# A change to a kernel

A Trainium2 kernel in Tile for eight cores. Each change is traced through the code before it is run; then its result is given, and at the end why.

## The inputs

From the reference program:

~~~python
D_MODEL = 2048
BATCH = 1
SEQ = 512
DEPTH = 2
HEAD_DIM = 128
GRID_W = 64
NA_HEADS = 6
NA_WIN_H = 8
NA_WIN_W = 16
DN_HEADS = 6
DN_CONV = 5
DN_CHUNK = 64
MEM_HEADS = 4
MEM_LEN = 256
DIFF_HEADS = 6
DIFF_VDIM = 2 * HEAD_DIM
Q_BLOCK = 128
ROPE_THETA = 10000.0
EPS = 1e-6
N_EVEN = (DEPTH + 1) // 2
N_ODD = DEPTH // 2
NA_W = NA_HEADS * HEAD_DIM
DN_W = DN_HEADS * HEAD_DIM
MEM_W = MEM_HEADS * HEAD_DIM
DIFF_W = DIFF_HEADS * DIFF_VDIM
MIX_W = NA_W + DN_W + MEM_W
EVEN_IN = 4 * NA_W + 4 * DN_W + 4 * DN_HEADS + 2 * MEM_W
ODD_IN = 4 * DIFF_W + 2 * MEM_W
kernel_name = 'hybrid_grid_encoder_block'
_drawn_inputs = setup_float32
def setup_float32(seed: int = 0) -> dict:
    key = jax.random.key(0)
    keys = iter(jax.random.split(key, 40))
    def nrm(shape, scale):
        return jax.random.normal(next(keys), shape, jnp.float32) * scale
    def gain(shape):
        return 1.0 + nrm(shape, 0.05)
    D = D_MODEL
    return {
        'x': nrm((BATCH, SEQ, D), 1.0),
        'mem': nrm((BATCH, MEM_LEN, D), 1.0),
        'mem_norm_g': gain((D,)),
        'e_ln_g': gain((N_EVEN, D)),
        'e_w_in': nrm((N_EVEN, D, EVEN_IN), D ** -0.5),
        'e_w_mem_kv': nrm((N_EVEN, D, 2 * MEM_W), D ** -0.5),
        'e_w_out': nrm((N_EVEN, MIX_W, D), MIX_W ** -0.5),
        'na_q_norm': gain((N_EVEN, HEAD_DIM)),
        'na_k_norm': gain((N_EVEN, HEAD_DIM)),
        'na_rpb': nrm((N_EVEN, NA_HEADS, 2 * NA_WIN_H - 1, 2 * NA_WIN_W - 1), 0.1),
        'dn_conv_w': nrm((N_EVEN, DN_CONV, 3 * DN_W), DN_CONV ** -0.5),
        'dn_a_log': jnp.log(jax.random.uniform(next(keys), (N_EVEN, 2, DN_HEADS), jnp.float32, 1.0, 16.0)),
        'dn_dt_bias': nrm((N_EVEN, 2, DN_HEADS), 0.1),
        'dn_out_norm': gain((N_EVEN, HEAD_DIM)),
        'e_mem_q_norm': gain((N_EVEN, HEAD_DIM)),
        'e_mem_k_norm': gain((N_EVEN, HEAD_DIM)),
        'o_ln_g': gain((N_ODD, D)),
        'o_w_in': nrm((N_ODD, D, ODD_IN), D ** -0.5),
        'o_w_mem_kv': nrm((N_ODD, D, 2 * MEM_W), D ** -0.5),
        'o_w_out': nrm((N_ODD, MIX_W, D), MIX_W ** -0.5),
        'df_q_norm': gain((N_ODD, HEAD_DIM)),
        'df_k_norm': gain((N_ODD, HEAD_DIM)),
        'df_lambda': nrm((N_ODD, 4, HEAD_DIM), 0.1),
        'df_subln': gain((N_ODD, DIFF_VDIM)),
        'o_mem_q_norm': gain((N_ODD, HEAD_DIM)),
        'o_mem_k_norm': gain((N_ODD, HEAD_DIM)),
    }
def setup_float32(seed=0):
    import zlib
    import numpy as np
    out = dict(_drawn_inputs(seed))
    spreads = {}
    factors = {'mem_norm_g': 8.0,
     'na_q_norm': 8.0,
     'na_k_norm': 8.0,
     'na_rpb': 8.0,
     'dn_dt_bias': 8.0,
     'dn_out_norm': 2.832,
     'e_mem_q_norm': 8.0,
     'e_mem_k_norm': 8.0,
     'df_q_norm': 3.924,
     'df_k_norm': 3.598,
     'df_subln': 12.436,
     'o_mem_q_norm': 8.0,
     'o_mem_k_norm': 8.0}
    for name, (base, spread) in spreads.items():
        noise = np.random.default_rng([zlib.crc32(name.encode()), seed]).standard_normal(out[name].shape)
        drawn = base * np.exp(spread * noise) if base else spread * noise
        out[name] = __import__('jax').numpy.asarray(drawn.astype(out[name].dtype))
    for name, factor in factors.items():
        out[name] = (out[name] * factor).astype(out[name].dtype)
    return out
def setup_inputs():
    return {k: jnp.asarray(v).astype(jnp.bfloat16) for k, v in setup_float32(0).items()}
~~~

## The kernel

This version passes the check below. Parts that the changes do not touch are left out, as marked.

~~~python
import math
import numpy as np
import ml_dtypes
import concourse.bass as bass
from concourse import mybir
BF = mybir.dt.bfloat16
F32 = mybir.dt.float32
HF = mybir.dt.float16
AF = mybir.ActivationFunctionType
OP = mybir.AluOpType
AX = mybir.AxisListType
EPS = 1e-6
D, T, HD = 2048, 512, 128
NEG = -1e30
SC = HD ** -0.5
LAM_INIT = 0.8 - 0.6 * math.exp(-0.3 * 1)
ET_ = mybir.EngineType
ORD = {ET_.PE, ET_.DVE, ET_.Activation}
CORES = ("core_a", "core_b", "hbm")
def input_shard_spec():
    return {"e_w_out": (None, None, CORES), "o_w_out": (None, None, CORES)}
def _consts():
# ... lines 23 to 63 left out
class _Order:
    def __init__(self):
        self.t = 0.0
        self.ev = {}
    def set(self, name, lat=0.0):
        self.ev[name] = self.t + lat
    def run(self, gens):
        q = [[g, r, None] for g, r in gens]
        while q:
            pick, best = None, None
            for e in q:
                r = e[1]
                if e[2] is not None:
                    if e[2] not in self.ev:
                        continue
                    r = max(r, self.ev[e[2]])
                if r <= self.t:
                    pick = e
                    break
                if best is None or r < best[0]:
                    best = (r, e)
            if pick is None:
                self.t, pick = best
            pick[2] = None
            try:
                y = next(pick[0])
            except StopIteration:
                q.remove(pick)
                continue
            if isinstance(y, str):
                pick[2] = y
            else:
                self.t += y[0]
                pick[1] = self.t + y[1]
def kernel(tc, ins, outs):
    nc = tc.nc
    out = outs[0] if isinstance(outs, (list, tuple)) else outs
    PE, V, A, G, SP = nc.tensor, nc.vector, nc.scalar, nc.gpsimd, nc.sync
    C = _consts()
# ... lines 103 to 108 left out
    d_coh = nc.inline_tensor(C["coh"], name="c_coh")
    pid = nc.partition_id()
    x, mem = ins["x"][0], ins["mem"][0]
    def kview(w):
        return w.rearrange("(k p) n -> p k n", p=128)
    w0 = kview(ins["e_w_in"][0])
# ... lines 115 to 119 left out
    with es:
        cp = es.enter_context(tc.sbuf_pool(name="cp", bufs=1))
        wk = es.enter_context(tc.sbuf_pool(name="wk", bufs=2))
        ps = es.enter_context(tc.psum_pool(name="ps", bufs=8))
        NB = {"ps": 2, "pj": 2, "iv": 4}
        def psf(tag="ps", shape=(128, 512), dt=F32):
            return ps.tile(list(shape), dt, name="pst_" + tag, tag=tag, bufs=NB[tag])
        def pst16(tag="ps"):
            return psf(tag, (128, 1024), HF)
        xr = cp.tile([128, 4, D], BF, name="xr")
        hx = cp.tile([128, 8, 2 * T + 8], HF, name="hx")
        W2 = cp.tile([128, 16, 4, 256], BF, name="W2")
        mixall = cp.tile([128, 8, 2, T], HF, name="mixall")
        hT2 = hx
        mine2 = cp.tile([128, 2 * T + 8], HF, name="mine2")
        mine = mine2[:, 0:2 * T].rearrange("p (a f) -> p a f", a=2)
        x1b = cp.tile([128, 2, T], HF, name="x1b")
        xown = cp.tile([128, 4, 256], BF, name="xown")
        oall = hx[:].bitcast(BF).rearrange("p r f -> p (r f)")[:, 0:8192].rearrange("p (t r f) -> p t r f", t=4, r=8)
        Wo = [xr[:, 2 * i:2 * i + 2, :].rearrange("p b d -> p (b d)").rearrange("p (k f) -> p k f", k=16) for i in range(2)]
        cbf = cp.tile([128, C["cbf"].shape[1]], BF, name="cbf")
        cmk = cp.tile([128, 512], BF, name="cmk")
        chf = cp.tile([128, C["chf"].shape[1]], HF, name="chf")
        cid = cp.tile([128, 128], BF, name="cid")
        idf = cp.tile([128, 128], F32, name="idf")
        uf = cp.tile([128, 4, 128], F32, name="uf")
        sel = cp.tile([128, 6], F32, name="sel")
        rowsE = cp.tile([16, 128], BF, name="rowsE")
        rowsA = cp.tile([37, 128], BF, name="rowsA")
        rowsB = cp.tile([11, 128], BF, name="rowsB")
        coh = cp.tile([62, 191], BF, name="coh")
        rp = cp.tile([16, 62], BF, name="rp")
        cols = cp.tile([128, 64], F32, name="cols")
        identb = cid[:]
        msk = cmk[:].rearrange("p (m i) -> p m i", m=4)
        lvm = cbf[:, 0:1792].rearrange("p (l d i) -> p l d i", l=7, d=2)
        cmask = cbf[:, 1792:1856]
        perm, cosT, sinT = chf[:, 0:128], chf[:, 128:640], chf[:, 640:1152]
        identh = cp.tile([128, 128], HF, name="identh")
# ... lines 159 to 161 left out
        abv = cp.tile([128, 2, 12], BF, name="abv")
        V.memset(rp[:], 0.0)
        SP.dma_start(out=cid[:], in_=d_cid[:, :])
        for cb in range(4):
            SP.dma_start(out=xr[:, :, cb * 512:(cb + 1) * 512], in_=xb[:, :, cb * 512:(cb + 1) * 512])
        A.dma_start(out=rowsE[:], in_=ins["e_ln_g"][0].rearrange("(k p) -> k p", p=128))
        R = {"e_ln": 0}
        def row(eng, tile, base, name, ap, n, cnt=[16]):
            R[name] = cnt[0]
            eng.dma_start(out=tile[cnt[0] - base:cnt[0] - base + n, :], in_=ap)
            cnt[0] += n
# ... lines 173 to 176 left out
        for nm in ["na_q_norm", "na_k_norm", "dn_out_norm", "e_mem_q_norm", "e_mem_k_norm", "o_mem_k_norm"]:
# ... lines 178 to 184 left out
        for nm in ["df_q_norm", "df_k_norm", "o_mem_q_norm"]:
# ... lines 186 to 189 left out
        ones = cp.tile([128, 128], BF, name="ones")
        V.memset(ones[:], 1.0)
        epsT = cp.tile([128, 1], F32, name="epsT")
        V.memset(epsT[:], EPS)
        lnsc = cp.tile([128, 1], F32, name="lnsc")
# ... lines 195 to 198 left out
        tp = psf("ps", (128, 1024), BF)
        PE.transpose(tp[:, :16], rowsE[:, :], identb[:16, :16])
        V.tensor_copy(cols[:, 0:16], tp[:, :16])
        def col(name, k=0):
            return cols[:, R[name] + k:R[name] + k + 1]
        def H2(k):
            return hx[:, k // 2, (k % 2) * T:(k % 2 + 1) * T]
        TAGS = ["iv", "ps", "iv", "pj"]
        ssx = cp.tile([128, 2, 4], F32, name="ssx")
        def sumsq(xt, ss, tb, hf, n, eng):
            junk = wk.tile([128, n], BF, name="junk", tag="PT")
            src = xt[:, tb, hf * n:(hf + 1) * n]
            if eng is A:
                A.activation(junk[:], src, AF.Square, accum_out=ss[:, hf, tb:tb + 1])
            else:
                V.scalar_tensor_tensor(out=junk[:], in0=src, scalar=1.0, in1=src, op0=OP.mult, op1=OP.mult, accum_out=ss[:, hf, tb:tb + 1])
        def xpose(xt, k, nb):
            p = psf(TAGS[k % 4], (128, 1024), BF)
            for b in range(nb):
                PE.transpose(p[:, b * 128:(b + 1) * 128], xt[:, b, k * 128:(k + 1) * 128], identb)
            return p[:, :nb * 128]
        def rowcol(ss, nb, nm):
            rc_ = cp.tile([128, nb], F32, name="rc" + nm)
            V.tensor_tensor(out=rc_[:], in0=ss[:, 0, :], in1=ss[:, 1, :], op=OP.add)
            A.activation(rc_[:], rc_[:], AF.Ln, scale=1.0 / D, bias=epsT[:])
            A.activation(rc_[:], rc_[:], AF.Exp, scale=-0.5)
            rcb = wk.tile([128, 4, 128], F32, name="rcb", tag="f32", bufs=6)
            V.tensor_copy(rcb[:, :nb, :], rc_[:].unsqueeze(2).to_broadcast([128, nb, 128]))
            pr = psf("iv")
            for tb in range(nb):
                PE.matmul(pr[:, tb * 128:(tb + 1) * 128], lhsT=rcb[:, tb, :], rhs=idf[:], start=(tb == 0), stop=(tb == nb - 1))
            Rb_ = cp.tile([128, nb * 128], F32, name="Rb" + nm)
            A.copy(Rb_[:], pr[:, :nb * 128])
            return rc_, Rb_
        for cb in range(4):
            for k in range(cb * 4, cb * 4 + 4):
                p = xpose(xr, k, 4)
                if k % 2:
                    A.activation(H2(k), p, AF.Copy, scale=col("e_ln", k))
                else:
                    V.tensor_scalar(out=H2(k), in0=p, scalar1=col("e_ln", k), scalar2=None, op0=OP.mult)
            if cb % 2:
                for tb in range(4):
                    sumsq(xr, ssx, tb, cb // 2, D // 2, A if tb % 2 else V)
        tp = psf("ps", (128, 1024), BF)
        PE.transpose(tp[:, :37], rowsA[:, :], identb[:37, :37])
        V.tensor_copy(cols[:, 16:53], tp[:, :37])
        rcx, Rbx = rowcol(ssx, 4, "x")
        def proj(wslice, hs, n=T, tag="pj"):
            p = psf(tag)
            m = 16 * len(hs)
            for i in range(m):
                PE.matmul(p[:, :n], lhsT=wslice(i % 16), rhs=hs[i // 16](i % 16), start=(i == 0), stop=(i == m - 1))
                if i % 4 == 3:
                    yield (0.9 * n / T, 0)
            return p
        def rms_bc(srcs, n, count, bias_exp=None, dt=F32, w=0, sqeng=None):
            sqs_ = []
            for s in srcs:
                sq = wk.tile([128, T], BF, name="sq", bufs=3)
# ... lines 259 to 265 left out
            l = wk.tile([128, T], F32, name="lnt", tag="f32", bufs=6)
            A.activation(l[:, :n], p[:, :n], AF.Ln, scale=1.0 / count, bias=epsT[:])
            r = wk.tile([128, T], dt, name="rbc", tag="f32", bufs=6) if dt == F32 else wk.tile([128, T], dt, name="rbcb", bufs=1)
# ... lines 269 to 273 left out
        def silu_to(dst, src, gain=None):
            e = wk.tile([128, T], F32, name="sge", tag="f32", bufs=6)
            A.activation(e[:], src, AF.Exp, scale=-1.0)
            A.activation(e[:], e[:], AF.Ln, bias=1.0)
            A.activation(e[:], e[:], AF.Exp, scale=-1.0)
            V.scalar_tensor_tensor(out=dst, in0=src, scalar=(1.0 if gain is None else gain), in1=e[:], op0=OP.mult, op1=OP.mult)
        def scaled(p, Rb_, n=T):
            y = wk.tile([128, T], F32, name="dy", tag="f32", bufs=6)
            V.tensor_tensor(out=y[:, :n], in0=p[:, :n], in1=Rb_[:, :n], op=OP.mult)
            return y
        def gate(dst, wslice, hs, Rb_, gain=None):
            p = yield from proj(wslice, hs)
            y = scaled(p, Rb_)
            silu_to(dst, y[:], gain)
        def softmax(sp, n, dst, mul=None):
            m = wk.tile([128, 1], F32, name="smm", bufs=4)
            V.tensor_reduce(out=m[:], in_=sp, axis=AX.X, op=OP.max, negate=True)
            e = wk.tile([128, T], HF, name="sme", bufs=3)
            s = wk.tile([128, 1], F32, name="sms", bufs=4)
            A.activation(e[:, :n], sp, AF.Exp, bias=m[:], accum_out=s[:])
            V.reciprocal(s[:], s[:])
            if mul is not None:
                V.tensor_tensor(out=s[:], in0=s[:], in1=mul, op=OP.mult)
            if dst is not None:
                V.tensor_scalar(out=dst, in0=e[:, :n], scalar1=s[:], scalar2=None, op0=OP.mult)
            return e, s
        def qknorm(wslice, hs, Rb_, gcol, dst, n=T):
            p = yield from proj(wslice, hs, n)
            y = scaled(p, Rb_, n)
            r = yield from rms_bc([y[:, :n]], n, HD, w=0.8)
            V.scalar_tensor_tensor(out=dst, in0=y[:, :n], scalar=gcol, in1=r[:, :n], op0=OP.mult, op1=OP.mult)
        gs = cp.tile([128, 3], F32, name="gs")
        for i, nm in enumerate(["na_q_norm", "e_mem_q_norm"]):
            V.tensor_scalar(out=gs[:, i:i + 1], in0=col(nm), scalar1=SC, scalar2=None, op0=OP.mult)
        def transpose_probs(Pt, nkb, PT, qb):
            p = pst16()
            for kb in range(nkb):
                PE.transpose(p[:, kb * 128:(kb + 1) * 128], Pt[:, kb * 128:(kb + 1) * 128], ident)
            src = p[:, :nkb * 128].rearrange("p (k q) -> p k q", k=nkb)
            if qb % 2:
                A.copy(PT[:, :nkb, qb * 128:(qb + 1) * 128], src)
            else:
                V.tensor_copy(PT[:, :nkb, qb * 128:(qb + 1) * 128], src)
        def mem_kv(ly, mTs, rm, Rm, Wk, Wv, KT, Vm):
            kn = ["e_mem_k_norm", "o_mem_k_norm"][ly]
            for a in range(2):
                yield from qknorm(lambda k: Wk[:, k, a * 128:(a + 1) * 128], mTs, Rm, col(kn), KT[:, a, :], 256)
            for mb in range(2):
                p = psf("pj")
                for k in range(16):
                    PE.matmul(p[:, :256], lhsT=mTs[0](k)[:, mb * 128:(mb + 1) * 128], rhs=Wv[:, k, :], start=(k == 0), stop=(k == 15))
                    if k % 4 == 3:
                        yield (0.45, 0)
                A.activation(Vm[:, mb, :], p[:, :256], AF.Copy, scale=rm[:, mb:mb + 1])
        def mem_attn(ly, qT, sg, KT, Vm):
            for a in range(2):
                PT = wk.tile([128, 4, T], HF, name="PT")
                for qb in range(4):
                    sp = psf()
                    PE.matmul(sp[:, :256], lhsT=qT[:, a, qb * 128:(qb + 1) * 128], rhs=KT[:, a, :], start=True, stop=True)
                    Pt = wk.tile([128, T], HF, name="Pt", bufs=3)
# ... lines 335 to 343 left out
        KT2 = cp.tile([128, 2, 256], HF, name="KT2")
        Vm2 = cp.tile([128, 2, 256], HF, name="Vm2")
        with tc.If(pid < 6) as cmp:
            with tc.sbuf_pool(name="a0", bufs=1) as ap:
                Wj = {}
                mixw = mixall[:].bitcast(BF).rearrange("p r a f -> p (r a f)").rearrange("p (i k n) -> p i k n", i=4, k=16)
                def ldw(nm, j):
                    if len(Wj) in (1, 2, 3, 4):
                        Wj[nm] = mixw[:, len(Wj) - 1]
                    else:
                        Wj[nm] = ap.tile([128, 16, 128], BF, name="W" + nm, tag="Wj", bufs=3)[:]
                    SP.dma_start(out=Wj[nm], in_=w0[:, :, bass.ds(pid * 128 + j * 768, 128)])
                ldw("dk", 5)
                SP.dma_start(out=uf[:, 0:2], in_=d_uf[:, :, :])
                SP.dma_start(out=cmk[:], in_=d_cmk[:, :])
                SP.dma_start(out=cbf[:], in_=d_cbf[:, :])
                Wv = ap.tile([128, 16, 152], BF, name="Wv")
                SP.dma_start(out=Wv[:, :, 128:152], in_=w0[:, :, 6144:6168])
                SP.dma_start(out=Wv[:, :, 0:128], in_=w0[:, :, bass.ds(pid * 128 + 2 * 768, 128)])
                for nm, j in [("dq", 4), ("dv", 6), ("nq", 0), ("nk", 1), ("ng", 3), ("dg", 7)]:
                    ldw(nm, j)
                for j in range(4):
                    SP.dma_start(out=W2[:, :, j, :], in_=w2[:, :, bass.ds(pid * 256 + j * 1536, 256)])
                SP.dma_start(out=chf[:], in_=d_chf[:, :])
                T2 = ap.tile([128, 16, 64], BF, name="T2")
                tp = psf("ps", (128, 1024), BF)
                PE.transpose(tp[:62, :16], rp[:, :], identb[:16, :16])
                rpT = ap.tile([62, 16], BF, name="rpT")
                V.tensor_copy(rpT[:], tp[:62, :16])
                V.tensor_scalar(out=uf[:, 2:4, :], in0=uf[:, 0:2, :], scalar1=-1.0, scalar2=None, op0=OP.mult)
                for e8 in range(2):
                    pb = psf("iv")
                    for e in range(32):
                        ee = e8 * 32 + e
                        PE.matmul(pb[:].rearrange("p (e r) -> p e r", r=16)[:, e, :], lhsT=coh[:, 63 - ee:191 - ee], rhs=rpT[:], start=(e == 0), stop=(e == 31))
                    V.tensor_tensor(out=T2[:, :, e8 * 32:(e8 + 1) * 32].rearrange("p r e -> p e r"), in0=pb[:].rearrange("p (e r) -> p e r", r=16),
                                    in1=cmask[:, e8 * 32:(e8 + 1) * 32].unsqueeze(2).to_broadcast([128, 32, 16]), op=OP.add)
                dg = ap.tile([128, 15, 128], BF, name="dg", tag="A", bufs=2)
                for j in (1, 0, 2):
                    for t in range(5):
                        V.tensor_scalar(out=dg[:, j * 5 + t, :], in0=identb, scalar1=col(f"conv{j}", t), scalar2=None, op0=OP.mult)
                cpad = ap.tile([128, 3, T + 4], HF, name="cpad", tag="A", bufs=2)
                G.memset(cpad[:], 0.0)
                H = [H2]
                S = _Order()
                raw = ap.tile([128, 3, T], HF, name="raw")
                khT = ap.tile([128, T], HF, name="khT")
                qhT = ap.tile([128, T], HF, name="qhT")
                kt = ap.tile([128, 4, 128], HF, name="kt")
                vv = ap.tile([128, 4, 128], HF, name="vv")
                vt = ap.tile([128, 4, 128], HF, name="vt")
                ba = ap.tile([128, 4, 24], F32, name="ba")
                Gc = ap.tile([128, 2, 4], F32, name="Gc")
                Ge = ap.tile([128, 2, 4], F32, name="Ge")
                ge = ap.tile([128, 2, 4], F32, name="ge")
                kds = ap.tile([128, 2, 4], F32, name="kds")
                bg = ap.tile([128, 2, 4], F32, name="bg")
                beta = ap.tile([128, 4, 2], F32, name="beta")
                nbeta = ap.tile([128, 4, 2], F32, name="nbeta")
                sgd = ap.tile([128, T], HF, name="sgd")
                sgn = ap.tile([128, T], HF, name="sgn")
                EGB, ET, E, RHS, KD, Am, qkT, qdT = [], [], [], [], [], [], [], []
                def dconv(nm, j):
                    p = yield from proj(lambda k: Wj[nm][:, k, :], H)
                    V.tensor_tensor(out=cpad[:, j, 2:2 + T], in0=p[:], in1=Rbx[:], op=OP.mult)
                    yield (0, 1.0)
                    p2 = psf()
                    for t in range(5):
                        PE.matmul(p2[:], lhsT=dg[:, j * 5 + t, :], rhs=cpad[:, j, t:t + T], start=(t == 0), stop=(t == 4))
                    silu_to(raw[:, j, :], p2[:])
                    yield (1.1, 3.0)
                def tok(src_, dst_):
                    p = pst16()
                    for b in range(4):
                        PE.transpose(p[:, b * 128:(b + 1) * 128], src_[:, b * 128:(b + 1) * 128], ident)
                    V.tensor_copy(dst_[:].rearrange("p b c -> p (b c)"), p[:, :512])
                def gen_gates():
                    for b in range(4):
                        p = psf("pj")
                        for k in range(16):
                            PE.matmul(p[:, :152], lhsT=H2(k)[:, b * 128:(b + 1) * 128], rhs=Wv[:, k, :], start=(k == 0), stop=(k == 15))
                        A.activation(vt[:, b, :], p[:, :128], AF.Copy, scale=rcx[:, b:b + 1])
                        V.tensor_scalar(out=ba[:, b, :], in0=p[:, 128:152], scalar1=rcx[:, b:b + 1], scalar2=None, op0=OP.mult)
                        yield (1.1, 0)
                    tmp = ap.tile([128, 16, 6], F32, name="batmp")
                    V.tensor_tensor(out=tmp[:], in0=ba[:].rearrange("p b (t h) -> p (b t) h", h=6),
                                    in1=sel[:].unsqueeze(1).to_broadcast([128, 16, 6]), op=OP.mult)
                    bs = ap.tile([128, 4, 4], F32, name="bs")
                    V.tensor_reduce(out=bs[:].rearrange("p b t -> p (b t)"), in_=tmp[:], axis=AX.X, op=OP.add)
                    tmp2 = ap.tile([128, 4, 6], F32, name="batmp2")
                    V.tensor_tensor(out=tmp2[:], in0=abv[:].rearrange("p a (t h) -> p (a t) h", h=6),
                                    in1=sel[:].unsqueeze(1).to_broadcast([128, 4, 6]), op=OP.mult)
                    ab = ap.tile([128, 4], F32, name="ab")
                    V.tensor_reduce(out=ab[:], in_=tmp2[:], axis=AX.X, op=OP.add)
                    ea = ap.tile([128, 2], F32, name="ea")
# ... lines 439 to 443 left out
                    z = ap.tile([128, 4, 2], F32, name="z")
                    V.tensor_tensor(out=z[:], in0=bs[:, :, 2:4], in1=ab[:, 2:4].unsqueeze(1).to_broadcast([128, 4, 2]), op=OP.add)
                    az = ap.tile([128, 4, 2], F32, name="az")
# ... lines 447 to 450 left out
                    g = ap.tile([128, 4, 2], F32, name="g")
                    V.scalar_tensor_tensor(out=g[:], in0=z[:], scalar=-1.0, in1=ea[:].unsqueeze(1).to_broadcast([128, 4, 2]), op0=OP.mult, op1=OP.mult)
                    gbs = []
                    for d in range(2):
                        gb = wk.tile([128, 4, 128], F32, name=f"gb{d}", tag="f32", bufs=6)
# ... lines 456 to 462 left out
                    for d in range(2):
# ... lines 464 to 467 left out
                        eg = ap.tile([128, T], HF, name=f"egb{d}", tag="B", bufs=6)
# ... lines 469 to 475 left out
                        for kind in (0, 1):
                            ex = wk.tile([128, 4, 128], F32, name="ex", tag="f32", bufs=6)
# ... lines 478 to 480 left out
                            t_ = ap.tile([128, 4, 128], HF, name=f"E{kind}{d}", tag="B", bufs=6)
# ... lines 482 to 490 left out
                def gen_dk():
# ... lines 492 to 503 left out
                    for d in range(2):
                        a_ = ap.tile([128, 4, 128], HF, name=f"Am{d}")
# ... lines 506 to 517 left out
                    for l in range(7):
                        Ps = []
                        for d in range(2):
# ... lines 521 to 524 left out
                            P_ = ap.tile([128, 4, 128], HF, name=f"Pl{d}", bufs=2)
                            V.tensor_tensor(out=P_[:], in0=pp[:].rearrange("p (b i) -> p b i", b=4),
                                            in1=lvm[:, l, d, :].unsqueeze(1).to_broadcast([128, 4, 128]), op=OP.mult)
                            Ps.append(P_)
                            yield (0.25, 0)
                        yield (0, 0.5)
                        for d in range(2):
                            P_ = Ps[d]
                            for b in range(4):
                                s_ = slice(b * 128, (b + 1) * 128)
                                PE.matmul(DTp[d][:, s_], lhsT=(ident if l == 0 else Ds[d][:, s_]), rhs=P_[:, b, :], start=False, stop=(b == 3), skip_group_check=True)
                            nDT = ap.tile([128, T], HF, name=f"DT{d}", bufs=2)
                            A.copy(nDT[:], DTp[d][:])
                            if l < 6:
# ... lines 539 to 541 left out
                                nD = ap.tile([128, T], HF, name=f"D{d}", bufs=2)
                                if d == 0:
                                    A.copy(nD[:], Dp[d][:])
                                else:
                                    V.tensor_copy(nD[:], Dp[d][:])
                                Ds[d] = nD
                            DTs[d] = nDT
                            yield (0.5, 0)
                        yield (0, 0.5)
                    yield "rhs"
                    UW = []
                    for d in range(2):
                        uw = ap.tile([128, 4, 256], HF, name=f"uw{d}", tag="A", bufs=2)
                        for hf in range(2):
                            p = psf()
                            for bb in range(2):
# ... lines 558 to 567 left out
                    AT, PT_ = {}, {}
                    for d in range(2):
                        order = [0, 1, 2, 3] if d == 0 else [3, 2, 1, 0]
                        for n in order[1:3]:
                            p = psf()
                            PE.matmul(p[:, :128], lhsT=UW[d][:, n, 128:256], rhs=KD[d][:, n, :], start=True, stop=True)
                            t_ = ap.tile([128, 128], HF, name=f"AT{d}", bufs=2)
# ... lines 575 to 580 left out
                        t_ = ap.tile([128, T], HF, name=f"PnT{d}", tag="B", bufs=6)
# ... lines 582 to 586 left out
                    for step in range(3):
                        new = []
                        for d in range(2):
# ... lines 590 to 595 left out
                            S_ = ap.tile([128, 128], HF, name=f"S{d}", bufs=3)
# ... lines 597 to 612 left out
                    t1 = wk.tile([128, T], F32, name="dnt", tag="f32", bufs=6)
# ... lines 614 to 616 left out
                def gen_dqv():
                    yield from dconv("dq", 0)
                    rq = yield from rms_bc([raw[:, 0, :]], T, 1.0, bias_exp=lnsc[:], dt=HF)
                    V.tensor_tensor(out=qhT[:], in0=raw[:, 0, :], in1=rq[:], op=OP.mult)
                    yield (0, 2.2)
                    yield "E"
                    pq = psf()
                    for b in range(4):
                        s_ = slice(b * 128, (b + 1) * 128)
                        PE.matmul(pq[:, s_], lhsT=khT[:, s_], rhs=qhT[:, s_], start=(b == 0), stop=(b == 3))
                    for d in range(2):
                        t_ = ap.tile([128, 4, 128], HF, name=f"qkT{d}")
                        V.tensor_tensor(out=t_[:].rearrange("p b i -> p (b i)"), in0=pq[:], in1=ET[d][:].rearrange("p b i -> p (b i)"), op=OP.mult)
                        qkT.append(t_)
                        t_ = ap.tile([128, T], HF, name=f"qdT{d}")
                        G.tensor_tensor(out=t_[:], in0=qhT[:], in1=EGB[d][:], op=OP.mult)
                        qdT.append(t_)
                    S.set("q", 2.5)
                    yield (0.3, 0)
                def gen_dv():
                    yield from dconv("dv", 2)
                    yield "E"
                    yield "kt"
                    tok(raw[:, 2, :], vv)
                    for d in range(2):
                        rh = ap.tile([128, 4, 256], HF, name=f"rhs{d}")
                        kd = ap.tile([128, 4, 128], HF, name=f"kd{d}")
                        G.tensor_tensor(out=rh[:, :, 0:128], in0=vv[:], in1=beta[:, :, d].unsqueeze(2).to_broadcast([128, 4, 128]), op=OP.mult)
                        G.tensor_tensor(out=rh[:, :, 128:256], in0=kt[:], in1=bg[:, d, :].unsqueeze(2).to_broadcast([128, 4, 128]), op=OP.mult)
                        G.tensor_tensor(out=kd[:], in0=kt[:], in1=kds[:, d, :].unsqueeze(2).to_broadcast([128, 4, 128]), op=OP.mult)
                        RHS.append(rh); KD.append(kd)
                    S.set("rhs", 5.0)
                    yield (0.3, 0)
                qT = ap.tile([128, T], HF, name="naq")
                kT = ap.tile([128, T], HF, name="nak")
                def gen_nq():
                    yield from qknorm(lambda k: Wj["nq"][:, k, :], H, Rbx, gs[:, 0:1], qT[:])
                    S.set("nq", 2.2)
                def gen_na():
                    yield from qknorm(lambda k: Wj["nk"][:, k, :], H, Rbx, col("na_k_norm"), kT[:])
                    S.set("nk", 2.2)
                    yield "nq"
                    yield "nk"
                    PT = wk.tile([128, 4, T], HF, name="PT")
                    for qb in range(4):
                        sp = psf()
                        PE.matmul(sp[:], lhsT=qT[:, qb * 128:(qb + 1) * 128], rhs=kT[:], start=True, stop=False)
                        PE.matmul(sp[:], lhsT=identb, rhs=T2[:, 7 - 2 * qb:15 - 2 * qb, :].rearrange("p a b -> p (a b)"), start=False, stop=True)
                        Pt = wk.tile([128, T], HF, name="Pt", bufs=3)
                        softmax(sp[:], T, Pt[:])
                        yield (0.43, 2.2)
                        transpose_probs(Pt, 4, PT, qb)
                        yield (0.3, 0)
                    yield (0, 0.6)
                    on = psf()
                    for kb in range(4):
                        PE.matmul(on[:], lhsT=vt[:, kb, :], rhs=PT[:, kb, :], start=(kb == 0), stop=(kb == 3))
                    yield (0.9, 0)
                    yield "sgn"
                    V.tensor_tensor(out=mine[:, 0, :], in0=on[:], in1=sgn[:], op=OP.mult)
                def gen_gt():
                    yield from gate(sgn[:], lambda k: Wj["ng"][:, k, :], H, Rbx)
                    S.set("sgn", 3)
                    yield from gate(sgd[:], lambda k: Wj["dg"][:, k, :], H, Rbx, col("dn_out_norm"))
                    S.set("sgd", 3)
                with tc.manual_schedule(engines=ORD):
                    S.run([(gen_dk(), 1), (gen_gates(), 4), (gen_dqv(), 8), (gen_dv(), 11), (gen_na(), 17), (gen_nq(), 14), (gen_gt(), 20)])
        with cmp.Else():
            with tc.sbuf_pool(name="a1", bufs=1) as ap:
                c = pid % 2
                mr = ap.tile([128, 2, D], BF, name="mr")
                mb_ = mem.rearrange("(b p) d -> p b d", p=128)
                SP.dma_start(out=mr[:], in_=mb_)
                Wq = ap.tile([128, 16, 256], BF, name="mWq", tag="mW", bufs=4)
                Wg = ap.tile([128, 16, 256], BF, name="mWg", tag="mW", bufs=4)
                SP.dma_start(out=Wq[:], in_=w0[:, :, bass.ds(c * 256 + 6168, 256)])
                Wkv = []
                for ly in range(2):
                    if ly == 0:
                        a_ = ap.tile([128, 16, 256], BF, name="mWk", tag="mW", bufs=4)[:]
                        b_ = ap.tile([128, 16, 256], BF, name="mWv", tag="mW", bufs=4)[:]
# ... lines 698 to 706 left out
                memT = ap.tile([128, 16, 256], HF, name="memT")
                memL = ap.tile([128, 16, 256], HF, name="memL")
                hlo = mixall[:].rearrange("p r a f -> p (r a) f")
                qT = ap.tile([128, 2, T], F32, name="mq")
                sg = ap.tile([128, 2, T], HF, name="msg")
                KT = ap.tile([128, 2, 256], F32, name="mKT")
                Vm = ap.tile([128, 2, 256], HF, name="mVm")
                with tc.manual_schedule(engines=ORD):
# ... lines 715 to 717 left out
                    ssm = ap.tile([128, 2, 2], F32, name="ssm")
# ... lines 719 to 721 left out
                    for k in range(16):
                        p = xpose(mr, k, 2)
                        A.activation(memT[:, k, :], p, AF.Copy, scale=col("mem_g", k))
                        V.scalar_tensor_tensor(out=memL[:, k, :], in0=p, scalar=col("mem_g", k), in1=memT[:, k, :], op0=OP.mult, op1=OP.subtract)
                    rm, Rm = rowcol(ssm, 2, "m")
                    S = _Order()
                    H = [H2, lambda k: hlo[:, k, :]]
                    M = [lambda k: memT[:, k, :], lambda k: memL[:, k, :]]
                    def gen_m():
                        for a in range(2):
                            yield from qknorm(lambda k: Wq[:, k, a * 128:(a + 1) * 128], H, Rbx, gs[:, 1:2], qT[:, a, :])
                        yield from mem_kv(0, M, rm, Rm, Wkv[0][0], Wkv[0][1], KT, Vm)
                        yield (0, 2)
                        yield "g"
                        yield from mem_attn(0, qT, sg, KT, Vm)
                    def gen_g():
                        for a in range(2):
                            yield from gate(sg[:, a, :], lambda k: Wg[:, k, a * 128:(a + 1) * 128], H[:1], Rbx)
                        S.set("g", 2)
                        yield from mem_kv(1, M, rm, Rm, Wkv[1][0], Wkv[1][1], KT2, Vm2)
                    S.run([(gen_m(), 0), (gen_g(), 0)])
        tp = psf("ps", (128, 1024), BF)
        PE.transpose(tp[:, :11], rowsB[:, :], identb[:11, :11])
        V.tensor_copy(cols[:, 53:64], tp[:, :11])
        V.tensor_scalar(out=gs[:, 2:3], in0=col("o_mem_q_norm"), scalar1=SC, scalar2=None, op0=OP.mult)
        SP.dma_start(out=xown[:], in_=xb[:, :, bass.ds(pid * 256, 256)])
        for i in range(2):
            SP.dma_start(out=Wo[i], in_=wout[i][:, :, :])
        GRP = [list(range(8))]
        def allgather(dst, src, pat):
            with tc.collective(replica_groups=GRP, shared_outs=[dst], sems=1) as cc:
                (recv,) = cc.sems
                cc.remote_dma_broadcast_einops(dst, src, remote_sem=recv, repeat=pat)
                cc.wait_inc(recv, 16, acquire=[dst])
        allgather(mixall[:], mine, "R p a f -> S p R a f")
        def kt_even(R_, a):
            if R_ < 6:
                return R_ if a == 0 else 6 + R_
            return 12 + (R_ - 6) * 2 + a
        pss = psf()
        sqs = []
        for a in range(2):
# ... lines 764 to 772 left out
            sq = wk.tile([128, T], BF, name="sq", bufs=3)
# ... lines 774 to 776 left out
        for tb in range(4):
# ... lines 778 to 781 left out
        V.tensor_tensor(out=sqv[:, 4:8], in0=pss[:, 0:4], in1=sqv[:, 0:4], op=OP.subtract)
        allgather(hT2[:], mine2[:], "R p f -> S p R f")
        rc8 = cp.tile([128, 2, 4], F32, name="rc8")
        V.tensor_reduce(out=rc8[:].rearrange("p a b -> p (a b)"), in_=hT2[:, :, 2 * T:2 * T + 8].bitcast(BF).rearrange("p r t -> p t r"), axis=AX.X, op=OP.add)
        rc, Rb = rowcol(rc8, 4, "1")
        H = [H2]
        with tc.If(pid < 6) as cmp:
            with tc.sbuf_pool(name="b0", bufs=1) as ap:
                lam = ap.tile([128, 2], F32, name="lam")
                l0 = R["lam"]
                V.tensor_tensor(out=lam[:], in0=cols[:, l0:l0 + 4:2], in1=cols[:, l0 + 1:l0 + 4:2], op=OP.mult)
                onef = ap.tile([128, 128], F32, name="onef")
# ... lines 794 to 797 left out
                nlam = ap.tile([128, 1], F32, name="nlam")
                V.scalar_tensor_tensor(out=nlam[:], in0=lam[:, 1:2], scalar=-LAM_INIT, in1=lam[:, 0:1], op0=OP.add, op1=OP.subtract)
                gq = ap.tile([128, 1], F32, name="gq")
                V.tensor_scalar(out=gq[:], in0=col("df_q_norm"), scalar1=SC, scalar2=None, op0=OP.mult)
                gsub = ap.tile([128, 2], F32, name="gsub")
                V.tensor_scalar(out=gsub[:], in0=cols[:, R["subln"]:R["subln"] + 2], scalar1=1.0 - LAM_INIT, scalar2=None, op0=OP.mult)
                QK = ap.tile([128, 4, T], HF, name="QK")
                Vd = ap.tile([128, 4, 256], HF, name="Vd")
                sg = ap.tile([128, 2, T], HF, name="dsg")
                S = _Order()
                def qk_one(i):
                    j, a = i // 2, i % 2
                    gcol = gq[:] if j == 0 else col("df_k_norm")
                    yb = ap.tile([128, T], HF, name="dyb", bufs=2)
# ... lines 812 to 815 left out
                    t1 = ap.tile([128, T], HF, name="rt1", bufs=2)
                    G.tensor_tensor(out=t1[:], in0=yb[:], in1=cosT, op=OP.mult)
                    t2 = ap.tile([128, T], HF, name="rt2", bufs=2)
# ... lines 819 to 822 left out
                def gen_v():
                    for b in range(4):
                        p = psf("pj")
                        for k in range(16):
                            PE.matmul(p[:, :256], lhsT=H2(k)[:, b * 128:(b + 1) * 128], rhs=W2[:, k, 2, :], start=(k == 0), stop=(k == 15))
                            if k % 4 == 3:
                                yield (0.45, 0)
                        A.activation(Vd[:, b, :], p[:, :256], AF.Copy, scale=rc[:, b:b + 1])
                    for a in range(2):
                        yield from gate(sg[:, a, :], lambda k: W2[:, k, 3, a * 128:(a + 1) * 128], H, Rb, gsub[:, a:a + 1])
                    S.set("gv", 3.0)
                PT = wk.tile([128, 4, T], HF, name="PT")
                def gen_att():
# ... lines 836 to 838 left out
                    for qb in range(4):
# ... lines 840 to 846 left out
                        Pt = wk.tile([128, T], HF, name="Pt", bufs=3)
# ... lines 848 to 867 left out
                    for a in range(2):
                        y = wk.tile([128, T], F32, name="dy", tag="f32", bufs=6)
# ... lines 870 to 873 left out
        with cmp.Else():
            with tc.sbuf_pool(name="b1", bufs=1) as ap:
                qT = ap.tile([128, 2, T], HF, name="mq2")
                sg = ap.tile([128, 2, T], HF, name="msg2")
                S = _Order()
                def gen_q():
                    for a in range(2):
                        yield from qknorm(lambda k: W2[:, k, 0, a * 128:(a + 1) * 128], H, Rb, gs[:, 2:3], qT[:, a, :])
                    yield (0, 2.2)
                    yield "g"
                    yield from mem_attn(1, qT, sg, KT2, Vm2)
                def gen_g2():
                    for a in range(2):
                        yield from gate(sg[:, a, :], lambda k: W2[:, k, 1, a * 128:(a + 1) * 128], H, Rb)
                    S.set("g", 1)
# ... lines 889 to 892 left out
        for tb in range(4):
# ... lines 894 to 911 left out
~~~

## The check

Each version is built for the chip and then run in the instruction-level simulator with its race detector on. The run must end, and the outputs must be finite and agree with the reference within bounds. A version can fail by a data race, a semaphore race, a deadlock, NaN or inf, wrong values, a read of memory that it has not written, or a refusal by the build. The simulator fills memory that was never written with NaN and refuses most reads of bytes that still belong to an earlier tile. Tile gives a tile its slot at its first write; tiles of one tag take their slots in the order in which the code first writes them, while other ready work may be reordered; a deadlock over slots is found when the kernel is built.

## Change 1, to the kernel above

~~~diff
--- before.py
+++ after.py
@@ -217,19 +217,23 @@
             for b in range(nb):
                 PE.transpose(p[:, b * 128:(b + 1) * 128], xt[:, b, k * 128:(k + 1) * 128], identb)
             return p[:, :nb * 128]
-        def rowcol(ss, nb, nm):
-            rc_ = cp.tile([128, nb], F32, name="rc" + nm)
+        rcT = cp.tile([128, 4], F32, name="rcT")
+        RbT = cp.tile([128, T], F32, name="RbT")
+        def rstd(ss, nb, nm):
+            rc_ = cp.tile([128, nb], F32, name="rc" + nm) if nb == 2 else rcT
             V.tensor_tensor(out=rc_[:], in0=ss[:, 0, :], in1=ss[:, 1, :], op=OP.add)
             A.activation(rc_[:], rc_[:], AF.Ln, scale=1.0 / D, bias=epsT[:])
             A.activation(rc_[:], rc_[:], AF.Exp, scale=-0.5)
             rcb = wk.tile([128, 4, 128], F32, name="rcb", tag="f32", bufs=6)
             V.tensor_copy(rcb[:, :nb, :], rc_[:].unsqueeze(2).to_broadcast([128, nb, 128]))
+            return rc_, rcb
+        def rowbc(rcb, nb, nm):
             pr = psf("iv")
             for tb in range(nb):
                 PE.matmul(pr[:, tb * 128:(tb + 1) * 128], lhsT=rcb[:, tb, :], rhs=idf[:], start=(tb == 0), stop=(tb == nb - 1))
-            Rb_ = cp.tile([128, nb * 128], F32, name="Rb" + nm)
+            Rb_ = cp.tile([128, nb * 128], F32, name="Rb" + nm) if nb == 2 else RbT
             A.copy(Rb_[:], pr[:, :nb * 128])
-            return rc_, Rb_
+            return Rb_
         for cb in range(4):
             for k in range(cb * 4, cb * 4 + 4):
                 p = xpose(xr, k, 4)
@@ -237,13 +241,12 @@
                     A.activation(H2(k), p, AF.Copy, scale=col("e_ln", k))
                 else:
                     V.tensor_scalar(out=H2(k), in0=p, scalar1=col("e_ln", k), scalar2=None, op0=OP.mult)
-            if cb % 2:
-                for tb in range(4):
-                    sumsq(xr, ssx, tb, cb // 2, D // 2, A if tb % 2 else V)
         tp = psf("ps", (128, 1024), BF)
         PE.transpose(tp[:, :37], rowsA[:, :], identb[:37, :37])
         V.tensor_copy(cols[:, 16:53], tp[:, :37])
-        rcx, Rbx = rowcol(ssx, 4, "x")
+        for tb in range(4):
+            for hf in range(2):
+                sumsq(xr, ssx, tb, hf, D // 2, A if tb % 2 else V)
         def proj(wslice, hs, n=T, tag="pj"):
             p = psf(tag)
             m = 16 * len(hs)
@@ -353,39 +356,45 @@
                     else:
                         Wj[nm] = ap.tile([128, 16, 128], BF, name="W" + nm, tag="Wj", bufs=3)[:]
                     SP.dma_start(out=Wj[nm], in_=w0[:, :, bass.ds(pid * 128 + j * 768, 128)])
+                Wv = ap.tile([128, 16, 152], BF, name="Wv")
+                SP.dma_start(out=Wv[:, :, 128:152], in_=w0[:, :, 6144:6168])
+                SP.dma_start(out=Wv[:, :, 0:128], in_=w0[:, :, bass.ds(pid * 128 + 2 * 768, 128)])
                 ldw("dk", 5)
                 SP.dma_start(out=uf[:, 0:2], in_=d_uf[:, :, :])
                 SP.dma_start(out=cmk[:], in_=d_cmk[:, :])
                 SP.dma_start(out=cbf[:], in_=d_cbf[:, :])
-                Wv = ap.tile([128, 16, 152], BF, name="Wv")
-                SP.dma_start(out=Wv[:, :, 128:152], in_=w0[:, :, 6144:6168])
-                SP.dma_start(out=Wv[:, :, 0:128], in_=w0[:, :, bass.ds(pid * 128 + 2 * 768, 128)])
                 for nm, j in [("dq", 4), ("dv", 6), ("nq", 0), ("nk", 1), ("ng", 3), ("dg", 7)]:
                     ldw(nm, j)
                 for j in range(4):
                     SP.dma_start(out=W2[:, :, j, :], in_=w2[:, :, bass.ds(pid * 256 + j * 1536, 256)])
                 SP.dma_start(out=chf[:], in_=d_chf[:, :])
                 T2 = ap.tile([128, 16, 64], BF, name="T2")
-                tp = psf("ps", (128, 1024), BF)
-                PE.transpose(tp[:62, :16], rp[:, :], identb[:16, :16])
-                rpT = ap.tile([62, 16], BF, name="rpT")
-                V.tensor_copy(rpT[:], tp[:62, :16])
                 V.tensor_scalar(out=uf[:, 2:4, :], in0=uf[:, 0:2, :], scalar1=-1.0, scalar2=None, op0=OP.mult)
-                for e8 in range(2):
-                    pb = psf("iv")
-                    for e in range(32):
-                        ee = e8 * 32 + e
-                        PE.matmul(pb[:].rearrange("p (e r) -> p e r", r=16)[:, e, :], lhsT=coh[:, 63 - ee:191 - ee], rhs=rpT[:], start=(e == 0), stop=(e == 31))
-                    V.tensor_tensor(out=T2[:, :, e8 * 32:(e8 + 1) * 32].rearrange("p r e -> p e r"), in0=pb[:].rearrange("p (e r) -> p e r", r=16),
-                                    in1=cmask[:, e8 * 32:(e8 + 1) * 32].unsqueeze(2).to_broadcast([128, 32, 16]), op=OP.add)
+                def gen_t2():
+                    tp = psf("ps", (128, 1024), BF)
+                    PE.transpose(tp[:62, :16], rp[:, :], identb[:16, :16])
+                    rpT = ap.tile([62, 16], BF, name="rpT")
+                    V.tensor_copy(rpT[:], tp[:62, :16])
+                    yield (0.1, 0.5)
+                    for e8 in range(2):
+                        pb = psf()
+                        for e in range(32):
+                            ee = e8 * 32 + e
+                            PE.matmul(pb[:].rearrange("p (e r) -> p e r", r=16)[:, e, :], lhsT=coh[:, 63 - ee:191 - ee], rhs=rpT[:], start=(e == 0), stop=(e == 31))
+                        V.tensor_tensor(out=T2[:, :, e8 * 32:(e8 + 1) * 32].rearrange("p r e -> p e r"), in0=pb[:].rearrange("p (e r) -> p e r", r=16),
+                                        in1=cmask[:, e8 * 32:(e8 + 1) * 32].unsqueeze(2).to_broadcast([128, 32, 16]), op=OP.add)
+                        yield (1.0, 0)
+                    S.set("t2", 1)
                 dg = ap.tile([128, 15, 128], BF, name="dg", tag="A", bufs=2)
                 for j in (1, 0, 2):
                     for t in range(5):
                         V.tensor_scalar(out=dg[:, j * 5 + t, :], in0=identb, scalar1=col(f"conv{j}", t), scalar2=None, op0=OP.mult)
                 cpad = ap.tile([128, 3, T + 4], HF, name="cpad", tag="A", bufs=2)
                 G.memset(cpad[:], 0.0)
+                rcx, rcb = rstd(ssx, 4, "x")
                 H = [H2]
                 S = _Order()
+                rbx = {}
                 raw = ap.tile([128, 3, T], HF, name="raw")
                 khT = ap.tile([128, T], HF, name="khT")
                 qhT = ap.tile([128, T], HF, name="qhT")
@@ -405,7 +414,7 @@
                 EGB, ET, E, RHS, KD, Am, qkT, qdT = [], [], [], [], [], [], [], []
                 def dconv(nm, j):
                     p = yield from proj(lambda k: Wj[nm][:, k, :], H)
-                    V.tensor_tensor(out=cpad[:, j, 2:2 + T], in0=p[:], in1=Rbx[:], op=OP.mult)
+                    V.tensor_tensor(out=cpad[:, j, 2:2 + T], in0=p[:], in1=rbx[0][:], op=OP.mult)
                     yield (0, 1.0)
                     p2 = psf()
                     for t in range(5):
@@ -422,6 +431,8 @@
                         p = psf("pj")
                         for k in range(16):
                             PE.matmul(p[:, :152], lhsT=H2(k)[:, b * 128:(b + 1) * 128], rhs=Wv[:, k, :], start=(k == 0), stop=(k == 15))
+                        if b == 0:
+                            rbx[0] = rowbc(rcb, 4, "x")
                         A.activation(vt[:, b, :], p[:, :128], AF.Copy, scale=rcx[:, b:b + 1])
                         V.tensor_scalar(out=ba[:, b, :], in0=p[:, 128:152], scalar1=rcx[:, b:b + 1], scalar2=None, op0=OP.mult)
                         yield (1.1, 0)
@@ -527,7 +538,7 @@
                                             in1=lvm[:, l, d, :].unsqueeze(1).to_broadcast([128, 4, 128]), op=OP.mult)
                             Ps.append(P_)
                             yield (0.25, 0)
-                        yield (0, 0.5)
+                        yield (0, 0.9)
                         for d in range(2):
                             P_ = Ps[d]
                             for b in range(4):
@@ -547,7 +558,7 @@
                                 Ds[d] = nD
                             DTs[d] = nDT
                             yield (0.5, 0)
-                        yield (0, 0.5)
+                        yield (0, 0.9)
                     yield "rhs"
                     UW = []
                     for d in range(2):
@@ -650,13 +661,14 @@
                 qT = ap.tile([128, T], HF, name="naq")
                 kT = ap.tile([128, T], HF, name="nak")
                 def gen_nq():
-                    yield from qknorm(lambda k: Wj["nq"][:, k, :], H, Rbx, gs[:, 0:1], qT[:])
+                    yield from qknorm(lambda k: Wj["nq"][:, k, :], H, rbx[0], gs[:, 0:1], qT[:])
                     S.set("nq", 2.2)
                 def gen_na():
-                    yield from qknorm(lambda k: Wj["nk"][:, k, :], H, Rbx, col("na_k_norm"), kT[:])
+                    yield from qknorm(lambda k: Wj["nk"][:, k, :], H, rbx[0], col("na_k_norm"), kT[:])
                     S.set("nk", 2.2)
                     yield "nq"
                     yield "nk"
+                    yield "t2"
                     PT = wk.tile([128, 4, T], HF, name="PT")
                     for qb in range(4):
                         sp = psf()
@@ -675,12 +687,12 @@
                     yield "sgn"
                     V.tensor_tensor(out=mine[:, 0, :], in0=on[:], in1=sgn[:], op=OP.mult)
                 def gen_gt():
-                    yield from gate(sgn[:], lambda k: Wj["ng"][:, k, :], H, Rbx)
+                    yield from gate(sgn[:], lambda k: Wj["ng"][:, k, :], H, rbx[0])
                     S.set("sgn", 3)
-                    yield from gate(sgd[:], lambda k: Wj["dg"][:, k, :], H, Rbx, col("dn_out_norm"))
+                    yield from gate(sgd[:], lambda k: Wj["dg"][:, k, :], H, rbx[0], col("dn_out_norm"))
                     S.set("sgd", 3)
                 with tc.manual_schedule(engines=ORD):
-                    S.run([(gen_dk(), 1), (gen_gates(), 4), (gen_dqv(), 8), (gen_dv(), 11), (gen_na(), 17), (gen_nq(), 14), (gen_gt(), 20)])
+                    S.run([(gen_gates(), 0), (gen_dk(), 3), (gen_dqv(), 8), (gen_dv(), 11), (gen_na(), 17), (gen_nq(), 14), (gen_t2(), 14), (gen_gt(), 20)])
         with cmp.Else():
             with tc.sbuf_pool(name="a1", bufs=1) as ap:
                 c = pid % 2
@@ -723,7 +735,10 @@
                         p = xpose(mr, k, 2)
                         A.activation(memT[:, k, :], p, AF.Copy, scale=col("mem_g", k))
                         V.scalar_tensor_tensor(out=memL[:, k, :], in0=p, scalar=col("mem_g", k), in1=memT[:, k, :], op0=OP.mult, op1=OP.subtract)
-                    rm, Rm = rowcol(ssm, 2, "m")
+                    rcx6, rcb = rstd(ssx, 4, "x6")
+                    Rbx = rowbc(rcb, 4, "x6")
+                    rm, rcb = rstd(ssm, 2, "m")
+                    Rm = rowbc(rcb, 2, "m")
                     S = _Order()
                     H = [H2, lambda k: hlo[:, k, :]]
                     M = [lambda k: memT[:, k, :], lambda k: memL[:, k, :]]
@@ -783,7 +798,8 @@
         allgather(hT2[:], mine2[:], "R p f -> S p R f")
         rc8 = cp.tile([128, 2, 4], F32, name="rc8")
         V.tensor_reduce(out=rc8[:].rearrange("p a b -> p (a b)"), in_=hT2[:, :, 2 * T:2 * T + 8].bitcast(BF).rearrange("p r t -> p t r"), axis=AX.X, op=OP.add)
-        rc, Rb = rowcol(rc8, 4, "1")
+        rc, rcb = rstd(rc8, 4, "1")
+        Rb = rowbc(rcb, 4, "1")
         H = [H2]
         with tc.If(pid < 6) as cmp:
             with tc.sbuf_pool(name="b0", bufs=1) as ap:
~~~

### Trace

1. Hunks in order.
   - `rowcol` splits into `rstd` (statistics, `rcb`) and `rowbc` (fp32 matmul into one `iv` bank, copy). Calls with nb == 4 share `rcT` and `RbT` in `cp`.
   - `sumsq` moves behind the `rowsA` transpose, with `tb` as the outer loop. The early `rowcol(ssx, 4, "x")` goes.
   - The `Wv` DMAs move ahead of `ldw("dk", 5)`.
   - The T2 build becomes `gen_t2`, and `pb` moves from `iv` to `ps`.
   - `rstd(ssx...)` comes before `S`, and `rbx = {}` is added. `dconv`, `gen_nq`, `gen_na` and `gen_gt` read `rbx[0]`, which `gen_gates` fills at b == 0.
   - Two yields become `(0, 0.9)`, `gen_na` yields `"t2"`, and the run list changes.
   - Else calls `rstd` and `rowbc` for x6 and m. The second phase calls them for "1".

2. Shapes of the split. For nb == 4, `ss[:, 0, :]` is [128,4] and `rcT` is [128,4]. `rowbc` copies `pr[:, :512]` into `RbT` [128,512]. For nb == 2, `rcm` is [128,2] and `Rbm` is [128,256]. The matmul output is 512 fp32, one bank, with start only at tb == 0; later slices have their bits cleared by it and overwrite. ACT reads PSUM and writes fp32 SBUF, which is legal. Two pairs of `cp` tiles become one pair, so space falls.

3. Does sharing `rcT` and `RbT` destroy a live value? `rcx` is read in `gen_gates`. `rbx[0]` is read in the projections of the first block. Else reads its own `Rbx` within `a1`. The write for "1" comes after both blocks and after `allgather(hT2[:], mine2[:], ...)`. Tile records the write-after-read on the same tile. The new values have the names `rc` and `Rb`, which `gen_v` and the gates read. Writing one `cp` tile in both branches is like `mixall`, which holds weights in one branch and `hlo` in the other. Each core takes one branch and writes both tiles there before reading.

4. `sumsq`: eight calls, tb 0..3 by hf 0..1, columns `hf * 1024` to `(hf + 1) * 1024`. First is `ss[:, 0, 0:1]` on VectorE, a middle one is `ss[:, 0, 2:3]`, last is `ss[:, 1, 3:4]` on ScalarE. All eight elements are written before either `rstd(ssx, ...)`. Each junk tile is 2048 bytes in tag `PT`, two slots, released by its own single writer. `xr` is overwritten only by the `Wo` DMAs after the block, so the reads are sound and their dependency is tracked.

5. Are names bound? `Rbx` is now assigned only in Else. Among printed lines of the If block, every former use is replaced: `dconv`, `nq`, `na`, and two gates. `gen_gates` uses `rcx` from the new `rstd`. Else closures use `Rbx`, assigned before `S.run`. The omitted lines of `gen_dk` and `rms_bc` cannot be checked.

6. Is `rbx[0]` filled before its first lookup? The `rbx[0]` lookups stand inside generator bodies, so each is evaluated when its generator is first advanced or later. At t = 0 the list head is `gen_gates`, ready 0, and is picked. It traces the 16 matmuls for b = 0, then runs `rbx[0] = rowbc(rcb, 4, "x")`, then yields 1.1. `gen_dk` is ready at 3, `nq` at 14, `na` at 17, `gt` at 20. No KeyError is possible. On chip, PE runs the rcb matmuls, ACT copies, and later VectorE products wait on that copy through the tile dependency.

7. Can `rcb` lose its slot? It is first written before the run, in tag `f32` with 6 slots, and its last reader is the `rowbc` in the first advance. No other `f32` tile is written between. In Else each `rcb` is consumed immediately. In the If block the VectorE copy of `rcb` comes before the manual region and depends only on ssx, Ln and Exp, so nothing in it waits for a PE instruction in that region.

8. `iv` slots: `pr` is written, read and released within the first advance. `gen_dk`, which holds `DTp[d]` and `Dp[d]` over yields, starts no earlier than t = 3. If those take the four `iv` banks, `gen_t2` at 14 would have blocked on `iv`; but `pb = psf()` uses `ps`, so it does not.

9. `ps` slots, two. In `gen_t2`, `tp` is copied by VectorE before `yield (0.1, 0.5)`, and each `pb` is read before `yield (1.0, 0)`. None is held over a yield. `on` in `gen_na` is held while it waits for `"sgn"`. Could T2's tiles meet it? `gen_na` yields `"t2"` before its first score, so `gen_t2` has finished. For other users, slots come from a free pool, so the second bank still serves tiles consumed at once. Any held `ps` tile in omitted `gen_dk` lines is not known.

10. `pj` slots, two, with `proj` holding one over yields of `(0.9, 0)`. The list order gives priority. Gates run b = 0..3 at t = 0, 1.1, 2.2, 3.3, each consumed before its yield, and are ahead of `gen_dk`. At 4.4 dk can project. An open projection is always ready, so dqv (8) finishes its projection before dv starts, and dv before nq. At 17 na may preempt an open nq: two open. gt starts only when neither is ready, hence with both projections closed. Never three, so no cycle of slots.

11. Event `"t2"`: `S.set("t2", 1)` runs on the resume after the second bank. Two e8 trips cover ee 0..31 and 32..63, with `coh` slices from 63:191 down to 0:128, inside 191 columns. T2 columns 0..63 are full before the read `T2[:, 7 - 2 * qb:15 - 2 * qb, :]`, which for qb = 0 is 7:15 and for qb = 3 is 1:9. VectorE has one PSUM input, with `cmask` in SBUF. `rpT` is written in the same generator before its first matmul.

12. Tags `Wj` and `A`: `Wv` is not in `Wj`, so the counts remain dk in a tile, dq, dv, nq, nk in `mixw[0..3]`, ng and dg in tiles: three slots of 3. `dg` and `cpad` still fill both `A` slots. `uw0` and `uw1` are written after `yield "rhs"`, set by `gen_dv` after its conv. The q conv precedes in `gen_dqv`: it starts at 8 with higher priority than dv. Even if its last part were late, its silu and conv are traced together after one `(0, 1.0)` pause, while dv has a whole 3.6 projection, a pause, and then its waits before `rhs`. `uw` therefore comes after all readers.

13. The 0.9 pauses alter only the trace order. Events still order `E`, `kt`, `rhs`, `q` in printed lines. Tile adds semaphores for whatever order results.

14. Else order: `rstd(ssx)`, `rowbc`, `rstd(ssm)`, `rowbc` follow `ssm`'s writers (partly omitted). `Rm` is [128,256] for n = 256, and `rm[:, mb:mb + 1]` has mb 0..1. Nothing is read unwritten.

15. Weighing: no fault follows from the printed lines. The riskiest new access is the deferred row broadcast `rbx[0]`, closed by `gen_gates` at 0 being first in the list and calling `rowbc` in its first advance. Next is T2 read late, closed by `yield "t2"`. The residual risk is a slot cycle in omitted `gen_dk` lines under the new order. The forecast is a pass.

Verdict before the run: it passes the check (chance of passing: 86 in 100).

### Result

The version passed the check.

## Why change 1 passed

A near version deadlocked:

~~~text
concourse.bass_interp.DeadlockException: Deadlock detected!
Tile pst_iv_961 (needed by I-962, InstMatmult from kernel.py::383) is waiting for a slot of tag 'iv' of pool 'ps' (bufs=4); all of that tag's slots are held by pst_iv_621, pst_iv_622, pst_iv_631, pst_iv_632.
If the tiles on a line above must be live at the same time, raise bufs= for their tag or give some of them another tag.
Core 0, ins I-963, InstMatmult from kernel.py::383 deadlocked waiting for instruction I-962, InstMatmult from kernel.py::383 to start in instruction I-963
Core 0, ins I-964, InstMatmult from kernel.py::383 deadlocked waiting for instruction I-962, InstMatmult from kernel.py::383 to start in instruction I-964
[cut]
~~~

From that version to this one:

~~~diff
--- before.py
+++ after.py
@@ -378,5 +378,5 @@
                     yield (0.1, 0.5)
                     for e8 in range(2):
-                        pb = psf("iv")
+                        pb = psf()
                         for e in range(32):
                             ee = e8 * 32 + e
~~~

Likely the easiest break was bank slots. The old code built T2 before `S.run`, in two `psf("iv")` tiles. `gen_t2` moves that build into the generator run at `(gen_t2(), 14)`, among the pieces of `gen_dk`, whose `DTp[d]` and `Dp[d]` live across yields.

The near version kept `pb = psf("iv")`. Its message says `pst_iv_961` waits for tag 'iv' (bufs=4), with all four slots held by `pst_iv_621`, `pst_iv_622`, `pst_iv_631` and `pst_iv_632`. Those are likely the two `DTp` and two `Dp`; their allocations are left out. I-963 and I-964, reported at the same source line as I-962, wait for it. Under `tc.manual_schedule(engines=ORD)` TensorE keeps the traced order, so the matmuls that would finish with those banks likely stand behind I-962.

The rule comes from the message: a tile cannot start while its tag's slots are all held. Here `pb = psf()` takes a `ps` bank. `V.tensor_tensor` reads it before `yield (1.0, 0)`, so `gen_t2` holds none over a pause.

The other new `iv` user, `rowbc`, is called from `gen_gates` in its first advance, before `gen_dk` at 3, and its bank is copied out at once.

The trace in hindsight. The forecast was right. Step 8 decided it: four `iv` banks held by `gen_dk` would have blocked `gen_t2`, and `pb = psf()` avoids them. The near version's message confirms that four held `iv` banks blocked the T2 matmul; it does not name `gen_dk` as the holder. Step 15 ranks `rbx[0]` as the riskiest access and T2 read late as next; the near version shows the bank tag was a real risk too. Steps 8 and 9 rest on left-out `gen_dk` allocations, step 5 on unseen lines of `gen_dk` and `rms_bc`, and step 12 on the unseen place of the k convolution. The pass settles, for build and simulator, the residual doubt of a slot cycle in `gen_dk`. A chip run is not run.

To carry over. When a PSUM build moves from before a manually ordered schedule into one of its generators, count the slots of its tag that other generators hold over their yields at that point, and check that its own tiles are read out before it yields.
